# A change to a kernel

A Trainium2 kernel in Tile. Each change is traced through the code before it is run; then its result is given, and at the end why.

## The reference

~~~python
import numpy as np
def setup_inputs():
    batch, seq, hidden, n_experts, expert_hidden = 16, 512, 512, 8, 2048
    return {
        "x": np.random.randn(batch, seq, hidden).astype(np.float32),
        "router_logits": np.random.randn(batch, seq, n_experts).astype(np.float32),
        "expert_weights": np.random.randn(n_experts, hidden, expert_hidden).astype(np.float32),
    }
def reference(x: np.ndarray, router_logits: np.ndarray,
              expert_weights: np.ndarray) -> np.ndarray:
    logits_max = np.max(router_logits, axis=-1, keepdims=True)
    probs = np.exp(router_logits - logits_max)
    probs = probs / np.sum(probs, axis=-1, keepdims=True)
    batch, seq, hidden = x.shape
    n_experts = expert_weights.shape[0]
    expert_hidden = expert_weights.shape[2]
    output = np.zeros((batch, seq, expert_hidden), dtype=np.float32)
    for e in range(n_experts):
        expert_out = np.matmul(x, expert_weights[e])
        output += probs[:, :, e:e+1] * expert_out
    return output.astype(np.float32)
import numpy as _np_drawn
_drawn = setup_inputs
def setup_inputs():
    _np_drawn.random.seed(117245765)
    return _drawn()
~~~

## The kernel

This version passes the check below. Parts that the changes do not touch are left out, as marked.

~~~python
from collections import deque
from contextlib import ExitStack, contextmanager
import concourse.bass as bass
import concourse.tile as tile
from concourse import bass_utils, mybir
from concourse.bass import ds, ts
from concourse._compat import with_exitstack
@with_exitstack
def kernel_body(
    ctx: ExitStack,
    tc: tile.TileContext,
    x: bass.AP,
    router_logits: bass.AP,
    expert_weights: bass.AP,
    out: bass.AP,
):
    nc = tc.nc
    P = 128
    f16 = mybir.dt.float16
    f32 = mybir.dt.float32
    ADD, SUB, MUL = mybir.AluOpType.add, mybir.AluOpType.subtract, mybir.AluOpType.mult
    AX = mybir.AxisListType.X
    B, S, H = x.shape
    E, _, EH = expert_weights.shape
    T = B * S
    C = H // P
    HE = E // 2
    NB = 512
    NH = EH // 2
    WARM = 10
    HQ = 256
    NHQ = T // HQ
    NI = NHQ // 2
    assert E == 8 and C == 4 and NH == 2 * NB
    x_f = x.flatten_outer_dims()
    out_f = out.flatten_outer_dims()
    dram = ctx.enter_context(tc.tile_pool(name="dram", bufs=1, space=bass.MemoryType.DRAM))
    wpool = ctx.enter_context(tc.tile_pool(name="wpool", bufs=15))
    zpool = ctx.enter_context(tc.tile_pool(name="zpool", bufs=8))
    spool = ctx.enter_context(tc.tile_pool(name="spool", bufs=3))
    xpool = ctx.enter_context(tc.tile_pool(name="xpool", bufs=10))
    hpool = ctx.enter_context(tc.tile_pool(name="hpool", bufs=12))
    cpool = ctx.enter_context(tc.tile_pool(name="cpool", bufs=1))
    K8 = 2 * C
    BLOCKS = ((0, 0), (1, 0), (0, 1), (1, 1))
    def x_tile():
        return xpool.tile([P, C, HQ], f16, name="xs", tag="x")
    def h_tile(shape, dtype):
        return hpool.tile(shape, dtype, name="h", tag="h")
    def half():
        return h_tile([P, NB], f32)
    tiny = cpool.tile([P, 1], f32, name="tiny")
    nc.vector.memset(tiny, 0.0)
    nc.scalar.activation(out=tiny, in_=tiny, func=mybir.ActivationFunctionType.Exp)
    with tc.tile_pool(name="psum0", bufs=1, space=bass.MemoryType.PSUM) as psum0:
        zero = h_tile([P, NB], f16)
        nc.vector.memset(zero, 0.0)
        every = psum0.tile([P, 8, NB], f32, name="every")
        for i in range(WARM):
            nc.tensor.matmul(every[:, i % 8, :], zero[:, 0:P], zero, start=True, stop=True)
    psum = ctx.enter_context(tc.tile_pool(name="psum", bufs=6, space=bass.MemoryType.PSUM))
    last = {}
    ordered = [False]
    def note(i):
        last[i.ins.engine] = i.ins
        if ordered[0]:
            tc.keep_in_program_order(i)
    def dve(i):
        last[i.ins.engine] = i.ins
        tc.keep_in_program_order(i)
    act = dve
    def tt(o, a, b, op):
        dve(nc.vector.tensor_tensor(out=o, in0=a, in1=b, op=op))
    @contextmanager
    def behind():
        with ExitStack() as stack:
            for i in list(last.values()):
                stack.enter_context(tc.issue_after(i))
            yield
    def sp(o, i):
        note(nc.sync.dma_start(out=o, in_=i))
    def pool(o, i, **how):
        note(nc.gpsimd.dma_start(out=o, in_=i, **how))
    def bank():
        return psum.tile([P, NB], f32, name="ps", tag="ps")
    def bank2():
        return psum.tile([P, NB], f32, name="pt", tag="pt", bufs=2)
    def mm(ps, z, w, start, stop):
        note(nc.tensor.matmul(ps, z, w, start=start, stop=stop, skip_group_check=True))
    stored = {}
    def new_w():
        return wpool.tile([P, K8, NB], f16, name="w", tag="w")
    def new_u():
        return zpool.tile([P, K8, HQ], f16, name="u", tag="u", bufs=1)
    def new_z():
        return zpool.tile([P, K8, HQ], f16, name="z", tag="z")
    def cast_w(q, kn, e, t, parts=1):
        k, n = kn
        for c in range(0, C, C // parts):
            pool(t[:, ds(c, C // parts), :],
                 expert_weights[(q // 10 - 1) * HE + 2 * k + e, ds(c * P, C * P // parts),
                                ds((q % 10 - 1) * NH + n * NB, NB)].rearrange("(c p) n -> p c n", p=P))
    def cast_block(q, kn, t=None, parts=1):
        t = new_w() if t is None else t
        for e in range(2):
            cast_w(q, kn, e, t[:, ds(e * C, C), :], parts if e == 0 else 1)
        return t
    def kept_w(what, kn):
        if (what, kn) not in stored:
            stored[what, kn] = dram.tile([P, K8, NB], f16, name="wd")
        return stored[what, kn]
    def fetch_w(what, kn):
        t = new_w()
        note(nc.scalar.dma_start(out=t, in_=stored[what, kn]))
        return t
    def inner_sums(b, t7=None):
        w = {1: b[0, 0], 2: b[1, 0], 3: b[1, 1], 7: t7 or b[0, 1]}
        def step(p, x, y):
            if p not in w:
                w[p] = new_w()
            tt(w[p], x, y, SUB)
        return w, {5: lambda: step(5, b[0, 1], b[0, 0]), 6: lambda: step(6, b[1, 1], w[5]),
                   4: lambda: step(4, b[1, 0], w[6]), 7: lambda: step(7, b[1, 1], b[0, 1])}
    def third_sums(w):
        t = new_w().rearrange("p (s c) (h n) -> p s c h n", s=2, h=2)
        t = {5: t[:, 0, :, 0], 6: t[:, 0, :, 1], 7: t[:, 1, :, 0], 4: t[:, 1, :, 1]}
        b = w.rearrange("p (k c) (h n) -> p k c h n", k=2, h=2)
        tt(t[5], b[:, 0, :, 1], b[:, 0, :, 0], SUB)
        tt(t[6], b[:, 1, :, 1], t[5], SUB)
        tt(t[7], b[:, 1, :, 1], b[:, 0, :, 1], SUB)
        tt(t[4], b[:, 1, :, 0], t[6], SUB)
        return {**t, 1: b[:, 0, :, 0], 2: b[:, 1, :, 0], 3: b[:, 1, :, 1]}
    def softmax(lg, J, pf):
        mx = h_tile([P, J], f32)
        dve(nc.vector.tensor_reduce(out=mx, in_=lg, axis=AX, op=mybir.AluOpType.max))
        tt(lg, lg, mx.unsqueeze(2).to_broadcast([P, J, E]), SUB)
        nc.scalar.activation(out=lg, in_=lg, func=mybir.ActivationFunctionType.Exp)
        sm = h_tile([P, J], f32)
        dve(nc.vector.tensor_reduce(out=sm, in_=lg, axis=AX, op=ADD))
        dve(nc.vector.reciprocal(out=sm, in_=sm))
        n = pf.shape[1]
        tt(pf, lg.rearrange("p j e -> p e j")[:, 0:n], sm.unsqueeze(1).to_broadcast([P, n, J]), MUL)
        return pf
# ... lines 144 to 146 left out
    ROWS = ("(p j) h -> p j h", "(j p) h -> p j h")
    def cast_x(j):
        pool(xs0[:, ds(j, 2), :], x_f[ds(j * HQ, HQ), :].rearrange(ROWS[j // 4], p=P))
    def load_lg0(t):
        rows = lg_f.rearrange("(q h) e -> q h e", h=2 * HQ)[ds(2 * t, 2), 0:HQ]
        tile_ = lg0[t].rearrange("p (q j) e -> p q j e", j=2)
        if t == 0:
            sp(tile_, rows.rearrange("q (p j) e -> p q j e", p=P))
        else:
            for q in range(2):
                sp(tile_[:, q], rows[q].rearrange("(j p) e -> p j e", p=P))
    lg0 = [cpool.tile([P, 4, E], f32, name=f"lg0_{t}") for t in range(2)]
# ... lines 159 to 161 left out
    ident = cpool.tile([P, P], f16, name="ident")
    nc.vector.memset(ident, 1.0)
    nc.gpsimd.affine_select(out=ident, in_=ident, compare_op=mybir.AluOpType.is_equal, fill=0.0, base=0,
                            pattern=[[-1, P]], channel_multiplier=1)
    b11 = {kn: new_w() for kn in BLOCKS}
    with behind():
        for kn in BLOCKS[:3]:
            cast_block(11, kn, b11[kn], 2 if kn == (0, 0) else 1)
    cast_x(4)
    cast_x(6)
    cast_block(11, BLOCKS[3], b11[BLOCKS[3]])
    def early_p(t):
        if t == 0:
            return softmax(lg0[t], 4, cpool.tile([P, HE, 4], f16, name="ph0"))
        pf = softmax(lg0[t], 4, cpool.tile([P, HE, 4], f32, name="pf0"))
        odd = pf.rearrange("p e (q j) -> p e q j", j=2)[:, :, :, 1]
        tt(odd[:, 0:2], odd[:, 0:2], odd[:, 2:4], ADD)
        ph = cpool.tile([P, HE, 4], f16, name="ph1")
        dve(nc.vector.tensor_copy(ph, pf))
        return ph
    def diag(p):
        d = h_tile([P, 4, P], f16)
        tt(d, ident.unsqueeze(1).to_broadcast([P, 4, P]), p.to_broadcast([P, 4, P]), MUL)
        return d
    def evacuate(o, ps, i):
        if i % 2:
            act(nc.scalar.copy(o, ps))
        else:
            dve(nc.vector.tensor_copy(o, ps))
    z0 = [zpool.tile([P, HE, C, P], f16, name="z", tag="z") for j in range(4)]
    ph0 = [early_p(0)]
    def diag_e(e):
        return diag(ph0[0][:, e].unsqueeze(2))
    def early_z0(e, d):
        for j in range(4):
            ps = bank()
            for c in range(C):
                mm(ps[:, ds(c * P, P)], xs0[:, j, ds(c * P, P)], d[:, j], c == 0, c == C - 1)
            evacuate(z0[j][:, e], ps.rearrange("p (c t) -> p c t", c=C), j)
    ones = cpool.tile([P, P], f16, name="ones")
    nc.vector.memset(ones, 1.0)
    xp1 = [[xpool.tile([P, C, HQ], f16, name=name, tag="x") for name in ("xT", "pT")] for t in range(2)]
    def diag_j(j):
        return diag(ph0[1][:, :, ds(j % 4, 1)])
    def early_xp1(j, d):
        t, rows = j // 2 - 2, ds(j % 2 * P, P)
        ps = (bank, bank2)[j % 2]()
        for c in range(C):
            mm(ps[:, ds(c * P, P)], xs0[:, j, ds(c * P, P)], ident, c == 0, c == C - 1)
        evacuate(xp1[t][0][:, :, rows], ps.rearrange("p (c t) -> p c t", c=C), 0)
        ps = (bank, bank2)[j % 2]()
        mm(ps, ones, d.rearrange("p e t -> p (e t)"), True, True)
        evacuate(xp1[t][1][:, :, rows], ps.rearrange("p (e t) -> p e t", e=HE), 1)
    R = 4
    J = HQ // R
    p_dram = dram.tile([NHQ, 3 * HE, HQ], f16, name="p_dram")
    lg_v = lg_f.rearrange("(h r j) e -> r h j e", r=R, j=J)
    lg_all = h_tile([P, J, E], f32)
    def load_logits():
        dve(nc.vector.memset(lg_all[:, 0, 0:1], 0.0))
        dve(nc.vector.memset(lg0[1][:, 0, 0:1], 0.0))
        load_lg0(1)
        for r in range(R):
            sp(lg_all[ds(r * NHQ, NHQ)], lg_v[r])
    def softmax_of_all():
        pf = softmax(lg_all, J, h_tile([P, E, J], f32))
        pq = h_tile([P, HE, J], f32)
        tt(pq, pf[:, 0:HE], pf[:, HE:E], ADD)
        low = ds(P // 2, P // 2)
        pv = pf.rearrange("p (s e) j -> p s e j", s=2)[low]
        tt(pv[:, :, 0:2], pv[:, :, 0:2], pv[:, :, 2:4], ADD)
        tt(pq[low, 0:2], pq[low, 0:2], pq[low, 2:4], ADD)
        ph = h_tile([P, 3 * HE, J], f16)
        act(nc.scalar.copy(ph[:, 0:E], pf))
        act(nc.scalar.copy(ph[:, E:], pq))
        for r in range(R):
            sp(p_dram[:, :, ds(r * J, J)], ph[ds(r * NHQ, NHQ)])
    kept = [dram.tile([2, HQ, NB], f32, name=f"kept_{i}") for i in range(NI)]
    ds_ = [diag_e(0), diag_e(1)]
    early_z0(0, ds_[0])
    ds_.append(diag_e(2))
    load_logits()
    early_z0(1, ds_[1])
    for n in range(2):
        ps = [bank2() if n == 0 and j < 2 else bank() for j in range(4)]
        for e in range(HE):
            if n == 0 and e < 2:
                early_z0(e + 2, ds_[e + 2])
                if e == 0:
                    ds_.append(diag_e(3))
            if n == 0 and e == 2:
                ph0.append(early_p(1))
                ds_ = [diag_j(j) for j in range(4, 8)]
                softmax_of_all()
                w, sums = inner_sums(b11, new_w())
                third = {1: third_sums(w[1])}
            for c in range(C):
                for j in range(4):
                    mm(ps[j], z0[j][:, e, c], b11[e // 2, n][:, e % 2 * C + c, :],
                       e + c == 0, e == HE - 1 and c == C - 1)
            if n == 1:
                for j in ((4, 5), (6, 7), (), ())[e]:
                    early_xp1(j, ds_[j - 4])
                if e == 0:
                    sums[5]()
                elif e == 1:
                    third[5] = third_sums(w[5])
        for j in range(4):
            o = half()
            act(nc.scalar.copy(o, ps[j]))
            sp(kept[j // 2][n].rearrange("(p j) m -> j p m", j=2)[j % 2], o)
    ordered[0] = True
    SLOT = 1.73
    STEPS = (1, 5, 6, 2, 7, 3, 4)
    HP = HQ // 2
    LAG = 0.3
    queue = deque()
    clock = {"pe": 0.0, "dve": 0.0}
    class Task:
        def __init__(self, cost, make):
            self.cost, self.make, self.done = cost, make, False
        def run(self):
            self.done = True
            clock["dve"] += self.cost
            self.make()
    def flush(task):
        while task is not None and not task.done:
            queue.popleft().run()
    def need(task):
        if task is not None and not task.done:
            flush(task)
            clock["pe"] = max(clock["pe"], clock["dve"])
    def later(cost, make, first=False):
        t = Task(cost, make)
        (queue.appendleft if first else queue.append)(t)
        return t
    def slack(slot=SLOT, lag=LAG):
        clock["dve"] = max(clock["dve"], clock["pe"])
        clock["pe"] += slot
        while queue and clock["dve"] < clock["pe"] - lag:
            queue.popleft().run()
    def evacuated(cost=0.69):
        clock["dve"] = max(clock["dve"], clock["pe"]) + cost
    x_dram = {}
    class XBlock:
        by_hook = False
        def __init__(self, h, tile_=None):
            self.h, self.t, self.xs, self.new = h, tile_, None, tile_ is not None
        def begin(self):
            if self.t is None and self.h in x_dram:
                self.t = xpool.tile([P, C, HQ], f16, name="xT", tag="x")
                sp(self.t, x_dram[self.h])
            elif self.t is None:
                self.xs = xpool.tile([P, HQ // P, H], f16, name="xs", tag="x")
                pool(self.xs, x_f[ds(self.h * HQ, HQ), :].rearrange("(j p) h -> p j h", p=P))
        def finish(self):
            if self.xs is not None:
                self.t = xpool.tile([P, C, HQ], f16, name="xT", tag="x")
                for j in range(HQ // P):
                    note(nc.sync.dma_start_transpose(out=self.t[:, :, ds(j * P, P)], in_=self.xs[:, j, :]))
                self.xs, self.new = None, True
        def store(self):
            if self.new:
                x_dram[self.h] = dram.tile([P, C, HQ], f16, name=f"x_{self.h}")
                sp(x_dram[self.h], self.t)
                self.new = False
    class PBlock:
        by_hook = False
        def __init__(self, h, first, tile_=None):
            self.h, self.first, self.t = h, first, tile_
        def begin(self):
            if self.t is None:
                self.t = xpool.tile([P, HE, HQ], f16, name="pT", tag="x")
                sp(self.t, p_dram[self.h, ds(self.first, HE), :].partition_broadcast(P))
        def finish(self):
            pass
        store = finish
    def times(z, k, xb, pb):
        tt(z.rearrange("p (e c) t -> p e c t", e=2), xb.t.unsqueeze(1).to_broadcast([P, 2, C, HQ]),
           pb.t[:, ds(2 * k, 2)].unsqueeze(2).to_broadcast([P, 2, C, HQ]), MUL)
    class Left:
        def __init__(self, xb, pb, less=None, of=None, kept=None, onto=None):
            self.xb, self.pb, self.less, self.of, self.kept, self.onto = xb, pb, less, of, kept, onto
            self.t, self.task, self.s2, self.i = [None, None], {}, None, None
            self.by_hook = False
        def half(self, k):
            need(self.task[k])
            return self.t[k]
        def make(self, k):
            if self.of is not None:
                need(self.of.task[k])
            if self.onto is not None:
                t = self.t[k] = self.onto.half(k)
                u = new_u()
                times(u, k, self.xb, self.pb)
                tt(t, u, t, SUB)
                return
            t = self.t[k] = new_z()
            times(t, k, self.xb, self.pb)
            if self.less is not None:
                u = new_u()
                times(u, k, *self.less)
                tt(t, t, u, SUB)
            if self.of is not None:
                tt(t, self.of.t[k], t, SUB)
            if self.kept is not None:
                tt(t, t, self.kept.half(k), SUB)
        def queue_make(self, k):
            cost = 1.22 + (2.45 if self.less is not None else 0) + (0 if not (self.of or self.kept or self.onto) else 1.23)
            self.task[k] = later(cost, lambda: self.make(k))
        def queue_s2(self):
            def make():
                self.s2 = spool.tile([P, K8, HP], f16, name="d", tag="d")
                tt(self.s2, self.t[0][:, :, ds(HP, HP)], self.t[0][:, :, ds(0, HP)], SUB)
            self.task["s2"] = later(0.69, make)
        def queue_i(self):
            def make():
                self.i = new_z()
                two = "p k (h t) -> p h k t"
                tt(self.i.rearrange(two, h=2), self.t[1].rearrange(two, h=2),
                   self.s2.unsqueeze(1).to_broadcast([P, 2, K8, HP]), SUB)
            self.task["i"] = later(1.22, make)
        def op(self, p):
            need(self.task[{1: 0, 5: 0, 6: "s2", 2: 1, 4: 1, 3: "i", 7: "i"}[p]])
            if p == 6:
                return self.s2
            t, i = {1: (self.t[0], 0), 5: (self.t[0], 1), 2: (self.t[1], 0), 4: (self.t[1], 1),
                    3: (self.i, 0), 7: (self.i, 1)}[p]
            return t[:, :, ds(i * HP, HP)]
    z_dram = {}
    class ZBlock:
        by_hook = False
        def __init__(self, q):
            self.q, self.t = q, None
        def begin(self):
            self.t = new_w().rearrange("p k (two t) -> p (k two) t", two=2)
            sp(self.t, z_dram[self.q])
        def finish(self):
            pass
        def half(self, k):
            return self.t[:, ds(k * K8, K8), :]
        store = finish
    class ZHalves:
        def __init__(self, q):
            self.q, self.t = q, {}
        def begin(self, k):
            self.t[k] = new_z()
            sp(self.t[k], z_dram[self.q][:, ds(k * K8, K8), :])
        def half(self, k):
            return self.t[k]
    class HalfLoadedLeft(Left):
        def __init__(self, xb, pb, kept, source):
            super().__init__(xb, pb, kept=kept)
            self.source = source
        def load(self):
            self.t[0] = new_z()
            sp(self.t[0], self.source)
        def queue_make(self, k):
            if k == 0:
                self.task[0] = None
            else:
                super().queue_make(k)
    class ZHalf:
        def __init__(self, q, place):
            self.q, self.place, self.t = q, place, None
        def begin(self):
            self.t = self.place()
            sp(self.t, z_dram[self.q][:, ds(K8, K8), :])
        def half(self, k):
            return self.t
    class Thirds:
        def __init__(self, a, b, weights, room=None, apart=True):
            self.a, self.b, self.weights, self.room, self.apart = a, b, weights, room, apart
            self.s, self.task = {}, {}
        def make(self, p):
            e0, e1 = ds(0, C), ds(C, C)
            a, b = self.a.t[0], self.b.t[0]
            if self.room is not None and p == 5:
                self.places = self.room()
            x, y, op = {5: (b[:, e0], b[:, e1], ADD), 6: (5, a[:, e0], SUB),
                        3: (a[:, e1], 6, SUB), 7: (a[:, e0], b[:, e0], SUB)}[p]
            o = h_tile([P, C, HQ], f16) if self.room is None else self.places[p]
            tt(o, *(self.s[v] if isinstance(v, int) else v for v in (x, y)), op)
            self.s[p] = o
        def queue(self):
            self.a.queue_make(0)
            self.b.queue_make(0)
            for p in (5, 6, 3, 7):
                self.task[p] = later(0.69, lambda p=p: self.make(p))
            for left in (self.a, self.b):
                left.queue_s2()
            for left in (self.a, self.b):
                left.queue_make(1)
        def op(self, p, part):
            need(self.task[7])
            a, b = self.a.t[0], self.b.t[0]
            z = {1: a[:, 0:C], 2: a[:, C:K8], 4: b[:, C:K8]}.get(p)
            return (self.s[p] if z is None else z)[:, :, ds(part * HP, HP)]
    class Right:
        def __init__(self, w=None, tasks=None):
            self.w, self.task = w, tasks or {}
        def build(self, b):
            self.w, sums = inner_sums(b)
            return sums
        def queue_sum(self, sums, p, first=False):
            def make():
                flush(self.task.get({6: 5, 7: 5, 4: 6}.get(p)))
                sums[p]()
            self.task[p] = later(2.29, make, first)
        def op(self, p):
            need(self.task.get(p))
            return self.w[p]
    class Twos:
        def __init__(self, a, b, weights):
            self.a, self.b, self.weights, self.s, self.task = a, b, weights, {}, None
        def make(self):
            e0, e1 = ds(0, C), ds(C, C)
            a, b = (left.t[1][:, :, ds(0, HP)] for left in (self.a, self.b))
            t = new_z().rearrange("p (s c) (two t) -> p s c two t", s=2, two=2)
            for i, (p, x, y, op) in enumerate(((5, b[:, e0], b[:, e1], ADD), (6, 5, a[:, e0], SUB),
                                               (3, a[:, e1], 6, SUB), (7, a[:, e0], b[:, e0], SUB))):
                self.s[p] = t[:, i // 2, :, i % 2]
                tt(self.s[p], *(self.s[v] if isinstance(v, int) else v for v in (x, y)), op)
        def queue(self):
            self.task = later(1.68, self.make)
        def op(self, r):
            need(self.task)
            if r in self.s:
                return self.s[r]
            left = self.b if r == 4 else self.a
            return left.op(2)[:, ds(0 if r == 1 else C, C), :]
    TN = {2: (0, 0), 3: (0, 1), 4: (1, 0), 7: (1, 1)}
    class Product:
        def __init__(self, right, left, sink, base=None, steps=STEPS):
            self.right, self.left, self.sink, self.base, self.steps = right, left, sink, base, steps
            self.loads, self.banks, self.o = [], {}, {}
            self.apart = self.two = False
        def step(self, p):
            b = "q" if p in (5, 3) else "b" if p == 2 else "x"
            if p in (1, 5):
                self.banks[b] = (bank if p == 1 else bank2)()
            z, w = self.left.op(p), self.right.op(p)
            for k in range(K8):
                mm(self.banks[b], z[:, k, :], w[:, k, :], p in (1, 5) and k == 0, k == K8 - 1)
        def post(self, p):
            x, q, b = (self.banks.get(n) for n in "xqb")
            if self.base is not None:
                self.post_on_base(p, x, q, b)
            else:
                self.post_alone(p, x, q, b)
            if p in TN:
                self.sink(TN[p], self.o[TN[p]])
        def post_alone(self, p, x, q, b):
            o = self.o
            if p == 1 and self.two:
                o[0, 0] = half()
                act(nc.scalar.copy(o[0, 0], x))
# ... lines 519 to 548 left out
    KEPT_Z = 14
    ORDER_7 = (14, 0, 2, 4, 6, 8, 10, 12)
    ND = 7
    ON_BASE = 14
    WITH_KEPT = (5, 1, 7, 9)
    def out_rows(q, odd, cols, tn):
        t, n = tn
        return out_f[ds((2 * q + odd) * HQ + t * HP, HP), ds(cols * NH + n * NB, NB)]
    def to_out(q, odd, cols, **how):
        return lambda tn, o: pool(out_rows(q, odd, cols, tn), o, **how)
    class Base:
        def __init__(self, source):
            self.source, self.t = source, {}
        def fetch(self, tn):
            self.t[tn] = half()
            sp(self.t[tn], self.source(tn))
        def __call__(self, tn):
            return self.t[tn]
    INNER = ((0, 0), (1, 1), (0, 1), (1, 0))
    stages = []
    hooks, late, wait_for = {}, {}, {}
    def at(stage, slot, make):
        hooks.setdefault((stage, slot), []).append(make)
    def add(*products):
        stages.append(products)
        return len(stages) - 1
    right = {r: Right() for r in (2, 5, 6, 7, 4, 3)}
    right[1] = Right(w, {p: Task(2.29, sums[p]) for p in (6, 7, 4)})
    lefts, xs, ps_, bases = {}, {}, {}, {}
    def xblock(h):
        if h not in xs:
            xs[h] = XBlock(h)
        return xs[h]
    def left_of(r, q, fresh=True):
        a, b = 2 * q, 2 * q + 1
        if r == 1:
# ... lines 585 to 601 left out
        if r == 6:
            pt = PBlock(a, P1)
            return Left(xblock(a), pt, of=lefts[5, q]), [xblock(a), pt]
        if r == 3 and q in EARLY:
            pa = PBlock(a, P2)
            return HalfLoadedLeft(xblock(a), pa, ZHalf(q, z_places[q]), operand3[q]), [xblock(a), pa]
        if r == 3 and q < KEPT_Z:
            pt, kept_z = PBlock(a, P2), ZBlock(q)
            return Left(xblock(a), pt, kept=kept_z), [xblock(a), pt, kept_z]
        pa, pb = PBlock(a, PQ), PBlock(b, PQ)
        return Left(xblock(a), pa, (xblock(b), pb)), [xblock(a), pa, xblock(b), pb]
    def kept_rows(q):
        return lambda tn: kept[q][tn[1], ds(tn[0] * HP, HP), :]
    def product(r, q, **how):
        left, loads = left_of(r, q)
# ... lines 617 to 619 left out
            def sink(tn, o):
                pool(kept_rows(q)(tn), o)
# ... lines 622 to 632 left out
            def base(tn):
                need(m1.task[tn])
                return m1.t[tn]
# ... lines 636 to 649 left out
    EARLY = {5: (5, 3), 8: (8, 3), 10: (10, 9)}
    operand3 = {q: dram.tile([P, K8, HQ], f16, name=f"operand3_{q}") for q in EARLY}
    z_room = []
    def z_place(i):
        def place():
            if i != 2:
                z_room.append(new_w().rearrange("p k (two t) -> p (k two) t", two=2))
            return z_room[-1][:, ds(i // 2 * K8, K8), :]
        return place
    z_places = {q: z_place(i) for i, q in enumerate((5, 8, 10))}
    def start_loads(stage):
        if stage < len(stages):
            for p in stages[stage]:
                for load in p.loads:
                    if not load.by_hook:
                        load.begin()
    def finish_loads(stage):
        if stage < len(stages):
            for p in stages[stage]:
                for load in p.loads:
                    load.finish()
    def store_loads(stage):
        if stage < len(stages):
            for p in stages[stage]:
                for load in p.loads:
                    load.store()
    def queue_left(left):
        if not left.task and not left.by_hook:
            left.queue_make(0)
            left.queue_s2()
            left.queue_make(1)
    thirds = {}
    def by_thirds(stage):
        some = stages[stage]
        left = thirds[stage]
        cols = [ds(i * HQ, HQ) for i in range(2)]
        place, keep = {}, {}
        def at_once(what):
            if what not in place:
                t = place[what] = (bank2 if what[0] == "x" else bank)()
                if what[0] in "gh":
                    some["gh".index(what[0])].banks["x" if what[1] == 1 else "q"] = t
            return place[what]
        slot = 0
        for n, (p, r) in enumerate(((1, 1), (5, 1), (1, 5), (1, 6), (5, 6), (5, 5), (1, 2),
                                    (1, 7), (5, 7), (1, 3), (1, 4), (5, 2), (5, 3), (5, 4))):
            if n in (0, 4, 7, 11):
                for make in hooks.get((stage, slot), ()):
                    make()
                slot += 1
                if slot == 2 and stage not in wait_for:
                    queue_lefts(stage + 1)
                if slot == 2 and stage not in late:
                    start_loads(stage + 2)
            x = at_once(("x", p))[:, cols[0]]
            q = at_once("q")[:, cols[p // 5]] if n > 1 else None
            g = at_once(("g", p))
            if r == 1:
                if left.apart and p == 1:
                    kept_ = zpool.tile([P, 2, NB], f32, name="z", tag="z")
                    keep = {1: kept_[:, 0], 5: kept_[:, 1]}
                elif not left.apart:
                    keep[p] = half()
            o = q if r in (5, 3) else g[:, cols[0]] if r == 2 else x
            z, w = left.op(r, p // 5), left.weights[p][r]
            for c in range(C):
                mm(o, z[:, c, :], w[:, c, :], (r == 1 or (p, r) == (1, 5)) and c == 0, c == C - 1)
            slack(0.4375, LAG if n < 6 else 1.3)
            if r == 1:
                act(nc.scalar.copy(g[:, cols[0]], x))
            elif r == 5:
                act(nc.scalar.copy(keep[p][:, cols[1]], q))
            elif r == 6:
                act(nc.scalar.copy(keep[p][:, cols[0]], x))
            elif r == 7:
                evacuated(0.42)
                tt(at_once(("h", p))[:, cols[1]], x, keep[p][:, cols[1]], ADD)
            elif r == 3:
                evacuated(0.42)
                tt(g[:, cols[1]], q, keep[p][:, cols[0]], ADD)
                if p == 1:
                    some[0].post(1)
                elif some[1].base is not None:
                    some[1].post(1)
            elif r == 4:
                act(nc.scalar.copy(place["h", p][:, cols[0]], x))
                if p == 1 and some[1].base is None:
                    some[1].post(1)
        for product in some:
            product.post(5)
        return 4
    twos = {}
    def by_twos(stage):
        some, of = stages[stage], twos[stage]
        c0, c1 = (ds(i * HQ, HQ) for i in range(2))
        x, q, g, h = bank2(), bank2(), bank(), bank()
        keep = []
        def small(r):
            o = q if r in (5, 3) else g if r == 2 else x
            o = o[:, c1 if o is q else c0]
            z, w = of.op(r), of.weights[2][r]
            for c in range(C):
                mm(o, z[:, c, :], w[:, c, :], r in (1, 5) and c == 0, c == C - 1)
            slack(0.4375, 1.3)
            if r == 1:
                act(nc.scalar.copy(g[:, c0], x[:, c0]))
            elif r == 5:
                keep.append(half())
                act(nc.scalar.copy(keep[0][:, c1], q[:, c1]))
            elif r == 6:
                act(nc.scalar.copy(keep[0][:, c0], x[:, c0]))
            elif r == 7:
                evacuated(0.42)
                tt(h[:, c1], x[:, c0], keep[0][:, c1], ADD)
            elif r == 3:
                evacuated(0.42)
                tt(g[:, c1], q[:, c1], keep[0][:, c0], ADD)
                end(0, g)
            elif r == 4:
                act(nc.scalar.copy(h[:, c0], x[:, c0]))
                end(1, h)
        def end(i, of):
            o = some[i].o[0, 0]
            evacuated()
            tt(o, of, o, ADD)
            some[i].sink((0, 0), o)
        def full(i, p):
            some[i].step(p)
            slack()
            some[i].post(p)
        for slot, todo in enumerate((((1,), (0, 6)), ((5,), (6,)), ((1, 6),), ((2,), (7,), (3,)), ((0, 7),), ((4,), (1, 7))), 4):
            for make in hooks.get((stage, slot), ()):
                make()
            for what in todo:
                (small if len(what) == 1 else full)(*what)
            if slot + 1 == 5:
                store_loads(stage + 1)
            if slot + 1 == 7:
                finish_loads(stage + 2)
        return 10
    def queue_lefts(stage):
        if stage in thirds:
            if not thirds[stage].task:
                thirds[stage].queue()
        elif stage < len(stages):
            for p in stages[stage]:
                queue_left(p.left)
    def run(stage):
        some = stages[stage]
        if stage in twos:
            twos[stage].queue()
        for p in some:
            p.left.queue_i()
        n = by_thirds(stage) if stage in thirds else 0
        if stage in twos:
            n = by_twos(stage)
        for i in range(n // 2, len(some[0].steps)):
            for p in some:
                for make in hooks.get((stage, n), ()):
                    make()
                p.step(p.steps[i])
                slack()
                p.post(p.steps[i])
                n += 1
                if n == wait_for.get(stage, 1):
                    queue_lefts(stage + 1)
                if n == late.get(stage, 1):
                    start_loads(stage + 2)
                if n == 5:
                    store_loads(stage + 1)
                if n == 7:
                    finish_loads(stage + 2)
    def fetch_at(stage, slot, base, *tns):
        for tn in tns:
            at(stage, slot, lambda tn=tn: base.fetch(tn))
    for q in range(2, 16, 2):
        add(product(1, q), product(1, q + 1))
    xs.clear()
    for q in (2, 4, 0, 6, 8, 10, 12, 14):
        add(product(2, q), product(2, q + 1))
    for q in (*WITH_KEPT, *range(ON_BASE, 16)):
        k = next(i for i, some in enumerate(stages) if products.get((2, q)) in some)
        for slot, tn in zip((8, 10, 12) if q >= ON_BASE else (10, 12, 13), INNER):
            fetch_at(k - 1, slot, bases[2, q], tn)
        fetch_at(k, 3, bases[2, q], INNER[3])
    xs.clear()
    k5 = add(product(5, 0), product(5, 1))
    add(product(6, 0))
    for q in range(1, 15):
        add(product(6, q), product(5, q + 1))
    k6 = add(product(6, 15))
    xs.clear()
    k7 = k6 + 1
    for q in ORDER_7:
        add(product(7, q), product(7, q + 1))
        add(product(4, q), product(4, q + 1))
    xs.clear()
    k3 = add(product(3, 5))
    for q in ((8, 10), (0, 14), (1, 2), (3, 4), (6, 7), (9, 11), (12, 13)):
        add(*(product(3, i) for i in q))
    end = add(product(3, 15))
    for stage in range(k7, k3, 2):
        late[stage] = 11
    late[k3 - 1] = 8
    def claim(of, tn):
        of[tn] = half()
    at(k6 - 1, 7, lambda: claim(products[5, 15].o, (1, 0)))
    def joined(q, tn):
        m1 = bases[6, q]
        m1.task[tn] = later(0.69, lambda: tt(m1.t[tn], m1.t[tn], products[5, q].o[tn], SUB), True)
    for q in range(16):
        k = k5 + 1 + q
        duo = len(stages[k - 1]) == 2
        for slot, tn in zip((2, 4, 6, 8) if duo else (1, 2, 3, 4), INNER):
            fetch_at(k - 1, slot, bases[6, q], tn)
        for tn, where in zip(INNER, ((k - 1, 12), (k - 1, 13), (k - 1, 13), (k, 3)) if duo
                             else ((k - 1, 5), (k - 1, 6), (k - 1, 6), (k, 3))):
            at(*where, lambda q=q, tn=tn: joined(q, tn))
    at(k6 - 1, 8, lambda: queue_left(lefts[7, 14]))
    def queue_halves(q, k):
        for i in range(2):
            lefts[7, q + i].queue_make(k)
        if k == 0:
            for i in range(2):
                lefts[7, q + i].queue_s2()
    for n, q in enumerate(ORDER_7[1:], 1):
        stage = k7 + 2 * n
        for i in range(2):
            lefts[7, q + i].by_hook = True
            for slot, tn in zip((7, 9, 12, 16), INNER):
                fetch_at(stage - 1 + (slot + i) // 14, (slot + i) % 14, bases[7, q + i], tn)
            for where, k in (((stage - 2, 12 + i), 0), ((stage - 1, 4), 1)):
                at(*where, lambda q=q + i, k=k: lefts[7, q].onto.begin(k))
        for slot, k in ((5, 0), (11, 1)):
            at(stage - 1, slot, lambda q=q, k=k: queue_halves(q, k))
    def wedge(kn, e):
        t = new_w()
        a, b = t[:, ds(0, C), :], t[:, ds(C, C), :]
        rows = ds(e * C, C)
        own = b11[kn][:, rows, :]
        def casts():
            cast_w(12, kn, e, a)
            cast_w(22, kn, e, b)
        def send(what, u):
            pool(kept_w(what, kn)[:, rows, :], u)
        def t3():
            u = new_u().rearrange("p (c two) t -> p c (two t)", two=2)
            tt(u, b, a, SUB)
            send("t3", u)
        def in_place():
            tt(own, own, a, SUB)
        def t2():
            send("b22", b)
            tt(a, b, own, ADD)
            send("t2", a)
        return casts, [t3, in_place, t2]
    def wedge_at(stage, slot, kn, e, then):
        made = []
        def begin():
            casts, made_ = wedge(kn, e)
            casts()
            made.extend(made_)
        def go_on():
            for make in made:
                later(1.22, make)
        at(stage, slot, begin)
        at(*then, go_on)
    b21, t2 = {}, {}
    def cast21(kn):
        b21[kn] = cast_block(21, kn)
    for kn, where in zip(((0, 0), (0, 1), (1, 1), (1, 0)), ((1, 8), (3, 2), (5, 0), (5, 9))):
        at(*where, lambda kn=kn: cast21(kn))
    def sums_at(stage, slot, r, of, ps, first=False):
        def go():
            if right[r].w is None:
                right[r].sums = right[r].build(of)
            for p in ps:
                right[r].queue_sum(right[r].sums, p, first)
        at(stage, slot, go)
# ... lines 929 to 932 left out
    ODD = 0, 1
    for i, (kn, e) in enumerate((kn, e) for kn in (ODD, (0, 0), (1, 1), (1, 0)) for e in range(2)):
        stage = ND + i - 2 if kn != ODD else 2 + 2 * i
        wedge_at(stage, 2, kn, e, (stage + 1, 0))
    def fetch_at_w(stage, slot, of, what, kn):
        at(stage, slot, lambda: of.__setitem__(kn, fetch_w(what, kn)))
    ORDER = ((0, 0), (0, 1), (1, 1), (1, 0))
    made = {}
    def cast_odd(q):
        made[q] = cast_block(q, ODD)
    def odd_t4():
        def make():
            tt(made[21], made[21], t2[ODD], SUB)
            pool(kept_w("t4", ODD), made.pop(21))
        later(2.29, make)
    def sums_in_place(part, b, r, cost):
        def one(p, o, x, y):
            def make():
                tt(o, x, y, SUB)
                part(p, o)
            return later(cost, make)
        one(5, b[0, 0], b[0, 1], b[0, 0])
        one(7, b[0, 1], b[1, 1], b[0, 1])
        one(6, b[1, 1], b[1, 1], b[0, 0])
        return one(4, b[1, 0], b[1, 0], b[1, 1])
# ... lines 958 to 961 left out
    for stage, slot, p in ((last2 - 2, 8, 5), (last2 - 1, 6, 6), (last2 - 1, 10, 7), (last2, 1, 4)):
# ... lines 963 to 965 left out
    sums_at(k5, 5, 6, t2, (7, 4))
    at(k5, 9, lambda: queue_left(stages[k5 + 2][0].left))
    def slots_after(stage, slot, n):
        slot += n
        while slot >= 7 * len(stages[stage]):
            slot -= 7 * len(stages[stage])
            stage += 1
        return stage, slot
    def part_of(what, kn, chunks):
        return kept_w(what, kn)[:, chunks, :]
# ... lines 976 to 979 left out
            def begin(b=b, j=j, chunks=chunks):
                flush(last_part[0])
                t = new_w()
                for i, kn in enumerate(ORDER):
                    b[kn] = t[:, ds(2 * i, 2), :]
                    load(b[kn], kn, j, chunks)
            def go_on(b=b, chunks=chunks):
                for kn in b:
                    if kn != ODD:
                        between(b[kn], kn, chunks)
            def end(b=b, chunks=chunks):
                last_part[0] = sums_in_place(lambda p, o: pool(part_of((r, p), (0, 0), chunks), o), b, r, 0.69)
            at(*slots_after(stage, slot, j * every), begin)
            if between is not None:
                at(*slots_after(stage, slot, j * every + when[0]), go_on)
            at(*slots_after(stage, slot, j * every + when[-1]), end)
    def cast_part(q):
        def load(t, kn, j, chunks):
            k, n = kn
            pool(t, expert_weights[(q // 10 - 1) * HE + 2 * k + j // 2, ds(j % 2 * 2 * P, 2 * P),
                                   ds((q % 10 - 1) * NH + n * NB, NB)].rearrange("(c p) n -> p c n", p=P))
        return load
    def load_part(what):
        def load(t, kn, j, chunks):
            pool(t, part_of(what, kn, chunks))
        return load
    def load_p4(t, kn, j, chunks):
        (load_part("t4") if kn == ODD else cast_part(21))(t, kn, j, chunks)
    def less_t2(t, kn, chunks):
        def make():
            tt(t, t, t2[kn][:, chunks, :], SUB)
            pool(part_of("t4", kn, chunks), t)
        later(0.69, make)
    by_parts(k5 + 2, 4, 38, 4, load_p4, less_t2, (9, 20))
    RAW = {1: (0, 0), 2: (1, 0), 3: (1, 1)}
    def turnover(stage, place, r, raw, every=3):
        right[r].w = {}
        def fetch(p):
            if p in RAW:
                right[r].w[p] = fetch_w(raw, RAW[p])
            else:
                right[r].w[p] = fetch_w((r, p), (0, 0))
        for i, p in enumerate(STEPS):
            at(*slots_after(stage, place + 1, every * i), lambda p=p: fetch(p))
    t3, ahead = {}, {}
    def begin_ahead():
        ahead[5] = fetch_w("t3", ODD)
    def ahead_part(e):
        ahead[e] = new_u().rearrange("p (c two) t -> p c (two t)", two=2)
        note(nc.scalar.dma_start(out=ahead[e], in_=part_of("t3", (0, 0), ds(e * C, C))))
    def ahead_sum(e):
        o = ahead[5][:, ds(e * C, C), :]
        right[7].task[5] = later(1.22, lambda: tt(o, o, ahead[e], SUB))
    at(k6 - 3, 1, begin_ahead)
    for e, load, go in ((0, (k6 - 3, 2), (k6 - 3, 9)), (1, (k6 - 3, 13), (k6 - 2, 6))):
        at(*load, lambda e=e: ahead_part(e))
        at(*go, lambda e=e: ahead_sum(e))
    for slot, kn in zip((2, 3, 4, 8), ((0, 0), (1, 0), (1, 1), ODD)):
        fetch_at_w(k6 - 1, slot, t3, "t3", kn)
    def build_7():
        right[7].sums = right[7].build(t3)
        right[7].w[5] = ahead[5]
    at(k6 - 1, 9, build_7)
    for stage, slot, p in ((k6 - 1, 11, 6), (k6, 4, 7)):
        sums_at(stage, slot, 7, t3, (p,), p == 6)
    sums_at(k7, 6, 7, t3, (4,), True)
    turnover(k6, 0, 4, "t4")
    def turnover_in_place(r, raw, loads, sums):
        w = right[r].w = {}
        def fetch(p):
            w[p] = fetch_w(raw, RAW.get(p, (0, 1)))
        def make(p):
            if p != 5:
                w[p] = new_w()
            if p == 5:
                flush(right[r].task[7])
            x, y = {7: (3, 5), 5: (5, 1), 6: (3, 5), 4: (2, 6)}[p]
            tt(w[p], w[x], w[y], SUB)
        for p, where in loads:
            at(*where, lambda p=p: fetch(p))
        for p, where in sums:
            def go(p=p):
                right[r].task[p] = later(2.29, lambda: make(p), True)
            at(*where, go)
    turnover_in_place(3, "b22", ((1, (k3 - 2, 4)), (5, (k3 - 2, 6)), (3, (k3 - 2, 9)), (2, (k3 - 2, 13))),
                      ((7, (k3 - 1, 3)), (5, (k3 - 1, 3)), (6, (k3 - 1, 10)), (4, (k3, 3))))
    for q in range(KEPT_Z):
        z_dram[q] = dram.tile([P, 2 * K8, HQ], f16, name=f"z_{q}")
        def keep_z(k, q=q):
            sp(z_dram[q][:, ds(k * K8, K8), :], lefts[6, q].t[k])
        k, half_way = k5 + 1 + q, 7 * len(stages[k5 + q]) * 9 // 14
        at(k - 1, half_way, lambda keep_z=keep_z: keep_z(0))
        at(k, 5, lambda keep_z=keep_z: keep_z(1))
    def load_z(q):
        load = products[3, q].loads[-1]
        load.by_hook = True
        return load.begin
    for stage, slot, q, k in ((k3 - 1, 2, 5, 0), (k3 - 1, 6, 5, 1), (k3 - 1, 7, 8, 0), (k3 - 1, 9, 10, 0),
                              (k3 - 1, 10, 8, 1), (k3 - 1, 12, 10, 1)):
        left = lefts[3, q]
        at(stage, slot, left.load if k == 0 else left.kept.begin)
    at(k3, 0, load_z(0))
    early_p = {}
    def early_begin(q):
        early_p[q] = PBlock(2 * q, P2, h_tile([P, 2, HQ], f16))
        sp(early_p[q].t, p_dram[2 * q, ds(P2, 2), :].partition_broadcast(P))
    def early_make(q):
        of = lefts[6, q]
        flush(of.task[0])
        u = new_u()
        times(u, 0, of.xb, early_p[q])
        tt(u, u, of.t[0], SUB)
        sp(operand3[q], u)
    for q, (stage, slot) in EARLY.items():
        at(*slots_after(k5 + stage - 1, slot, 7), lambda q=q: early_begin(q))
        at(k5 + stage, slot, lambda q=q: later(2.45, lambda: early_make(q), True))
    third2, third3 = {}, {}
    def third_at(stage, slot, of, r, p):
        def make():
            of[p] = third_sums(right[r].w[p])
        at(stage, slot, lambda: later(2.76, make))
    third_at(1, 5, third, 1, 2)
    for stage in range(2, ND - 1):
        twos[stage] = Twos(*(p.left for p in stages[stage]), third)
        for p in stages[stage]:
            p.two = True
    third_at(ND, 5, third2, 2, 1)
    third_at(ND, 7, third2, 2, 5)
    third_at(k3 - 2, 12, third3, 3, 1)
    third_at(k3 - 1, 6, third3, 3, 5)
    wait_for[k3 - 1] = 9
    wait_for[k3] = 1
    third4 = {}
    def third_places():
        t = new_w().rearrange("p (s c) (h n) -> p s c h n", s=2, h=2)
        small = [t[:, i // 2, :, i % 2] for i in range(4)] + [x_tile() for i in range(2)]
        for p in (1, 5):
            w = right[4].w[p].rearrange("p (k c) (h n) -> p k c h n", k=2, h=2)
            b = {kn: w[:, kn[0], :, kn[1]] for kn in BLOCKS}
            third4[p] = {1: b[0, 0], 2: b[1, 0], 3: b[1, 1], 7: b[0, 1]}
            for r in (5, 6, 4):
                third4[p][r] = small.pop(0)
    def third_sum(p, r):
        def make():
            t = third4[p]
            x, y = {5: (7, 1), 6: (3, 5), 4: (2, 6), 7: (3, 7)}[r]
            tt(t[r], t[x], t[y], SUB)
        later(0.69, make)
    at(k7, 6, third_places)
    for i, r in enumerate((5, 6, 4)):
        for j, p in enumerate((1, 5)):
            at(k7, 8 + 2 * i + j, lambda p=p, r=r: third_sum(p, r))
    for p in (1, 5):
        at(k7 + 1, 6, lambda p=p: third_sum(p, 7))
    def add_kept(q, n, t):
        pool(out_f[ds(2 * q * HQ + t * HP, HP), ds(n * NB, NB)], kept[q][n, ds(t * HP, HP), :], accum_op=ADD)
    for n, q in enumerate(q for q in range(ON_BASE) if q not in WITH_KEPT):
        for i in range(4):
            where = (k7 + 2, 18 * n + 4.5 * i) if n < 8 else (k3 + 5, 14 * (n - 8) + 3.5 * i)
            at(*slots_after(where[0], 0, int(where[1])), lambda q=q, i=i: add_kept(q, i // 2, i % 2))
    finish = products[3, 15]
    finish.base = Base(lambda tn: out_rows(15, 0, 1, tn))
    finish.sink = lambda tn, o: sp(out_rows(15, 0, 1, tn), o)
    for slot, tn in zip((6, 8, 10, 12), INNER):
        fetch_at(end - 1, slot, finish.base, tn)
    finish.steps = (1, 5, 6, 3, 7, "2a", 4, "2b")
    cols = {"2a": ds(0, NB // 2), "2b": ds(NB // 2, NB // 2)}
    ends = {}
    def step_at_end(p, step=finish.step):
        if p not in cols:
            return step(p)
        z, w, c = finish.left.op(2), finish.right.op(2), cols[p]
        for k in range(K8):
            mm(ends[p][:, c], z[:, k, :], w[:, k, c], False, k == K8 - 1)
    def post_at_end(p, post=finish.post):
        o = finish.base((0, 0))
        if p == 1:
            for half_, c in cols.items():
                ends[half_] = bank()
                tt(ends[half_][:, c], finish.banks["x"][:, c], o[:, c], ADD)
        elif p in cols:
            c = cols[p]
            rows = out_rows(15, 0, 1, (0, 0))[:, c]
            if p == "2a":
                dve(nc.vector.tensor_copy(o[:, c], ends[p][:, c]))
                sp(rows, o[:, c])
            else:
                act(nc.scalar.copy(o[:, c], ends[p][:, c]))
                note(nc.scalar.dma_start(out=rows, in_=o[:, c]))
        else:
            post(p)
    finish.step, finish.post = step_at_end, post_at_end
    for stage in range(1, ND):
        thirds[stage] = Thirds(*(p.left for p in stages[stage]), third)
    for stage in range(ND + 1, last2):
        thirds[stage] = Thirds(*(p.left for p in stages[stage]), third2)
    def room_w():
        t = new_w().rearrange("p (s c) (two t) -> p s c two t", s=2, two=2)
        return {p: t[:, i // 2, :, i % 2] for i, p in enumerate((5, 6, 3, 7))}
    def room_u():
        u = new_u()
        return {5: u[:, ds(0, C)], 6: u[:, ds(C, C)], 3: x_tile(), 7: x_tile()}
    for stage in range(k7 + 3, k3, 2):
        thirds[stage] = Thirds(*(p.left for p in stages[stage]), third4, room_u, False)
    for stage in range(k3 + 1, end):
        thirds[stage] = Thirds(*(p.left for p in stages[stage]), third3, room_w, False)
    need_first = [right[1].task[p] for p in (6, 7, 4)]
    for p in (2, 3):
        lefts[1, p].queue_make(0)
    queue.append(need_first[0])
    for p in (2, 3):
        lefts[1, p].queue_s2()
    for p in (2, 3):
        lefts[1, p].queue_make(1)
    queue.extend(need_first[1:])
    start_loads(1)
    store_loads(0)
    finish_loads(1)
    for k in range(len(stages)):
        run(k)
_INS = ['x', 'router_logits', 'expert_weights']
_OUTS = [((16, 512, 2048), 'float32')]
def kernel(**inputs):
    import numpy as _np
    import concourse.bacc as _bacc
    import concourse.tile as _tile
    from concourse import mybir as _mybir
    from concourse.bass_utils import run_bass_kernel_spmd as _run
    nc = _bacc.Bacc("TRN2", target_bir_lowering=False, num_devices=1)
    arrays, args = {}, []
    for name in _INS:
        a = _np.ascontiguousarray(inputs[name])
        if a.dtype.kind in "iu":
            a = a.astype(_np.int64)
        arrays[f"in_{name}_dram"] = a
        args.append(nc.dram_tensor(f"in_{name}_dram", a.shape, _mybir.dt.from_np(a.dtype), kind="ExternalInput").ap())
    for i, (shape, dtype) in enumerate(_OUTS):
        dt = _mybir.dt.from_np(_np.dtype(dtype))
        args.append(nc.dram_tensor(f"out_{i}_dram", shape, dt, kind="ExternalOutput").ap())
    with _tile.TileContext(nc) as tc:
        kernel_body(tc, *args)
    r = _run(nc, [arrays], core_ids=[0])
    got = tuple(r.results[0][f"out_{i}_dram"] for i in range(len(_OUTS)))
    return got[0]
~~~

## The check

Each version is built for the chip and then run in the instruction-level simulator with its race detector on. The run must end, and the outputs must be finite and agree with the reference within bounds. A version can fail by a data race, a semaphore race, a deadlock, NaN or inf, wrong values, a read of memory that it has not written, or a refusal by the build. The simulator fills memory that was never written with NaN and refuses most reads of bytes that still belong to an earlier tile. Tile gives a tile its slot at its first write; tiles of one tag take their slots in the order in which the code first writes them, while other ready work may be reordered; a deadlock over slots is found when the kernel is built.

## Change 1, to the kernel above

~~~diff
--- before.py
+++ after.py
@@ -1103,6 +1103,11 @@
         twos[stage] = Twos(*(p.left for p in stages[stage]), third)
         for p in stages[stage]:
             p.two = True
+    third_at(9, 6, third2, 2, 2)
+    for stage in (10,11,12,):
+        twos[stage] = Twos(*(p.left for p in stages[stage]), third2)
+        for p in stages[stage]:
+            p.two = True
     third_at(ND, 5, third2, 2, 1)
     third_at(ND, 7, third2, 2, 5)
     third_at(k3 - 2, 12, third3, 3, 1)
~~~

### Trace

1. The single hunk adds `third_at(9, 6, third2, 2, 2)`: at stage 9, slot 6, it queues a 2.76 task in which `third_sums(right[2].w[2])` writes one extra `wpool` tile (tag "w", 15 slots) into `third2[2]`. It also registers `Twos` for stages 10, 11 and 12 with `third2` and sets `p.two`. That touches zpool tag "z", hpool tag "h", and the banks of `by_twos`.

2. Stage numbers. The first `add` loop gives stages 0 to 6, and ND=7. Operand 2 follows as q=2,4,0,6,8,10,12,14 at stages 7 to 14, so k5=15. Stages 10, 11 and 12 hold q=(6,7), (8,9) and (10,11). They also receive `Thirds` with `third2`, provided `last2`, whose definition is left out, is above 12.

3. Is `third2[2]` written before it is read? For these tasks, queued without `first`, the queue is FIFO. The task is queued at stage 9, and `Twos.make` for stage 10 is queued in `run(10)`. `of.op(1)` calls `need(self.task)`, which flushes everything ahead of it. The weights exist before `small(2)` reads them; closed.

4. Are the operands legal? `tt` works on f16 SBUF views, and matmul takes [P,HP] by [P,HQ] slices with C=4 contractions into a 256-column f32 half bank. These are the shapes of stages 2 to 5. They fit.

5. Do the products in these stages carry bases? `WITH_KEPT` = (5,1,7,9), so q=7 (stage 10) and q=9 (stage 11) have one. `end` reads `some[i].o[0, 0]`. `post_alone` fills it when `two` is set, but `post_on_base` is left out. Whether it does the same stays open, and no verdict rests on it.

6. Which w tiles are live at stage 10? In `wedge`, `own = b11[kn]...` is rewritten in place by `tt(own, own, a, SUB)` and is never sent to DRAM. Operand 5's right side appears to need it from stage 15 (that build is left out), giving 4 tiles. `right[2]`, built by `inner_sums`, holds four `b21` tiles plus new ones for 5, 6 and 4: 7 tiles, used through stage 14. `third2[1]` and `third2[5]` add 2, used through stage 13. Sum: 13. The new `third2[2]` makes 14, held until `small(4)` of stage 12.

7. Wedge tiles: for i=2..7 the stage is ND+i-2 = 7..12. `begin` at slot 2 does `new_w()` and two Pool casts, and `go_on` at slot 0 of the next stage queues three 1.22 tasks. The wedge of stage 9 is therefore worked in stage 10, while the wedge of stage 10 begins at its slot 2.

8. Is the stage 9 wedge finished before that slot 2? `run(10)` queues `Twos` (1.68) and two `queue_i` tasks (1.22 each) first: 4.12 ahead of the wedge's three. `t2` starts after a further 2.44, at about 6.56. In `by_thirds`, slot 2's hooks run at n=7, after 7 x 0.4375 = 3.06 of PE clock, less the lag. `need(self.task[7])` covers only earlier tasks. So the casts of wedge 10 are emitted before `send("b22", b)` and `send("t2", a)` of wedge 9.

9. The count there is 14 + wedge 9 + wedge 10 = 16 against 15 slots. Without the new tile the same moment has 13 + 2 = 15, exactly the pool, even with `t2` starting at about 4.9. The constant agrees with the count.

10. Can the sixteenth tile simply wait? Its first write is a Pool DMA through `note`, and `ordered[0]` is True, so Pool keeps program order. Wedge 9's tile can be released only after its two sends, which are Pool DMAs later in that order. The other occupants are read in later stages: `third2` by PE up to stage 13, `right[2]` up to 14, `b11` later still. PE and DVE are also held in program order, and wedge 10's own DVE tasks need its casts. The cast waits for a slot, the slot for a send, and the send for the cast.

11. Other places: `keep.append(half())` and `o[0, 0]` put more h tiles beside the fetched bases of q=7 and q=9. The h total cannot be formed with the posts left out. In `by_twos` the banks are two "pt" and two "ps", the same tags as before.

12. Weighing: step 5 is an unseen possibility, whereas the cycle over w slots follows from the counts and from Pool order, with some dependence on the omitted `right[2]` and `right[5]` lines. The forecast is a slot deadlock found at build, first at stage 10, slot 2.

Verdict before the run: it deadlocks (chance of passing: 14 in 100).

### Result

The version deadlocked.

~~~text
DeadlockException: Deadlock detected!
Tile w_3002 (needed by I-3003, InstDMACopy from kernel.py::83) is waiting for a slot of tag 'w' (without tag= or offset=, a tile's tag is its name) of pool 'wpool' (bufs=15); all of that tag's slots are held by w_107, w_108, w_109, w_110, w_1314, w_1787, w_1970, w_2218, w_2240, w_2276, w_2404, w_2441, w_2765, w_2992, w_924.
Tile h_3202 (needed by I-3203, InstTensorTensor from kernel.py::73) is waiting for a slot of tag 'h' (without tag= or offset=, a tile's tag is its name) of pool 'hpool' (bufs=12); all of that tag's slots are held by h_2888, h_2916, h_2931, h_3022, h_3029, h_3047, h_3076, h_3151, h_3177, h_3187, h_3190, h_3200.
Tile xT_3244 (needed by I-3245, InstDMACopy from kernel.py::81) is waiting for a slot of tag 'x' of pool 'xpool' (bufs=10); all of that tag's slots are held by pT_2745, pT_2749, pT_2977, pT_2981, pT_3242, xT_2743, xT_2747, xT_2975, xT_2979, xT_3240.
If the tiles on a line above must be live at the same time, raise bufs= for their tag or give some of them another tag.
  line 1224, in kernel: with _tile.TileContext(nc) as tc:
~~~

## Trying a fix

Steps 8 to 10 found it: w_3002 is the sixteenth live w tile, and its Pool cast I-3003 precedes the sends that free stage 9's wedge. The h and x lines likely follow. Wedges 11 and 12 repeat it; each must begin after its predecessor's sends.

~~~diff
--- before.py
+++ after.py
@@ -904,7 +904,10 @@
             send("t2", a)
         return casts, [t3, in_place, t2]
+    last_wedge = [None]
     def wedge_at(stage, slot, kn, e, then):
         made = []
         def begin():
+            if stage > 9:
+                flush(last_wedge[0])
             casts, made_ = wedge(kn, e)
             casts()
@@ -912,5 +915,5 @@
         def go_on():
             for make in made:
-                later(1.22, make)
+                last_wedge[0] = later(1.22, make)
         at(stage, slot, begin)
         at(*then, go_on)
@@ -934,5 +937,5 @@
     for i, (kn, e) in enumerate((kn, e) for kn in (ODD, (0, 0), (1, 1), (1, 0)) for e in range(2)):
         stage = ND + i - 2 if kn != ODD else 2 + 2 * i
-        wedge_at(stage, 2, kn, e, (stage + 1, 0))
+        wedge_at(stage, 10 if stage > 9 else 2, kn, e, (stage + 1, 0))
     def fetch_at_w(stage, slot, of, what, kn):
         at(stage, slot, lambda: of.__setitem__(kn, fetch_w(what, kn)))
~~~

At slot 10 the flush puts the previous wedge's sends ahead of the new casts in Pool order, so 14 resident tiles plus one wedge make 15. Stage 12's slot 10 also follows the last read of third2[2]. Risks are left-out w allocations, z room for Twos, and whether post_on_base adds the first product for q=7 and q=9 when two is set. No tile is added, so passing is more likely than not. Chance of passing: 57 in 100.

The patched version gave wrong values.

~~~text
output 0 (16, 512, 2048): relative error 4.658e-02 (under 2e-2 is asked for); farthest at (9, 82, 57): -9.281352996826172 for -57.15504837036133
~~~

### A second try, on top of the first

The first deadlock is gone, and a value fault that it hid now shows. Element (9, 82, 57) is token 9 x 512 + 82 = 4690: row block 18, offset 82, column 57. That is product (2, 9), quadrant (0, 0), in stage 11; 9 is in WITH_KEPT, so it has a base. end adds the small products onto o[0, 0], which post_alone filled with step 1 under two. The left-out post_on_base likely seeds a b bank from x and the base, as post_at_end seeds ends, and leaves o[0, 0] holding the base alone, so step 1 is lost. Product (2, 7) in stage 10 has the same slip; running that stage with `Twos` set it off. Mending post serves both and keeps all three stages.

~~~diff
--- before.py
+++ after.py
@@ -506,5 +506,8 @@
         def post(self, p):
             x, q, b = (self.banks.get(n) for n in "xqb")
-            if self.base is not None:
+            if self.base is not None and self.two and p == 1:
+                o = self.o[0, 0] = self.base((0, 0))
+                tt(o, x, o, ADD)
+            elif self.base is not None:
                 self.post_on_base(p, x, q, b)
             else:
~~~

o[0, 0] now holds base plus step 1 before end adds the small products. The tt reads one PSUM operand and takes no bank. Two experts of eight missing from 2 of 256 quadrants predict an error near 4.4e-2, close to the reported 4.658e-2. Remaining risks are the rounding of the extra f16 sums against 2e-2 and other work in post_on_base at step 1; post_at_end replaces that step wholly, which speaks against it. Chance of passing: 84 in 100.

The patched version passed the check.

The patched version passes, so the three stages run with `Twos` and the check meets neither fault; it was not run on a chip. It cures both. The wedge casts of stages 10 to 12 start later, giving up overlap with the wedge before. The later slot and the `flush` were not tested apart. What `post_on_base` does stays a guess, supported by the predicted error and the pass. For these products, "which post_alone filled" is false: `post` sends products with a base to `post_on_base`.

## Why change 1 failed

The deciding rule is the stated Tile rule that a tile takes its slot at its first write. With `ordered[0]` True, `note` keeps Pool in program order, so a cast that waits for a slot also holds back every later send. Before the change the same order was harmless, because the long-lived tiles and two wedges came to exactly 15.

The second rule concerns values: `end` adds onto `o[0, 0]`, so step 1 has to be there already. `post_alone` puts it there under `two`. The stages with `Twos` before the change hold operand 1 products, likely without a base, so `post_on_base` likely never met `two`.

On a chip. The build stops while the instructions are being ordered, so no program exists and nothing reaches a chip.

The trace in hindsight. The forecast of a deadlock at stage 10, slot 2 was right, and steps 6 to 10 decided it. Step 8 is false in "4.12 ahead of the wedge's three": `third2[2]`, queued at (9, 6), likely was still queued too, since `w_2992` is numbered after the x tiles of 2975 to 2981 that stage 10 starts to load. That adds 2.76, giving 6.88 ahead and at least 9.32, not "about 6.56", before `t2`; the finding only gets stronger. Step 2 rested on the left-out `last2`, and step 6 guessed at operand 5's use of `b11`. The doubt in step 5 about products with a base was a real second fault, seen once the deadlock was gone. The doubt in step 11 about the h total did not come true: the patched version builds.

To carry over. When a change keeps one more long-lived tile in a tag that is already full at its peak, recount the slots where the next short-lived tile is first written, and check whether the instruction that frees a slot comes later on the same in-order queue, or waits for one that does. When it also sends new products down a special path, check that each of their variants, such as one with a base, supports that path.
